# A change to a kernel

A Trainium2 kernel in raw Bass. Each change is traced through the code before it is run; then its result is given, and at the end why.

## The inputs

From the reference program:

~~~python
D_MODEL = 1024
BATCH = 1
SEQ = 256
DEPTH = 1
HEAD_DIM = 64
N_HEADS_A = D_MODEL // (2 * HEAD_DIM)
N_HEADS_B = D_MODEL // (2 * HEAD_DIM)
WIDTH_A = N_HEADS_A * HEAD_DIM
WIDTH_B = N_HEADS_B * HEAD_DIM
MIX_WIDTH = WIDTH_A + WIDTH_B
N_IDX_HEADS = 8
IDX_DIM = 64
TOPK_MAX = 256
D_FF = 2816
N_BUCKETS = 32
MAX_DISTANCE = 128
SPARSE_BLOCK = 32
SB_BLOCK = 128
N_SUBLAYERS = 3
N_MOD = 3 * N_SUBLAYERS
EPS = 1e-6
IN_SIZES = [WIDTH_A, WIDTH_A, WIDTH_A, N_IDX_HEADS * IDX_DIM, IDX_DIM, N_IDX_HEADS,
            WIDTH_B, WIDTH_B, WIDTH_B]
IN_COLS = sum(IN_SIZES)
IN_SPLITS = list(np.cumsum(IN_SIZES)[:-1])
FOURIER_GROUPS = 4
FOURIER_WIDTH = D_MODEL // 2
FOURIER_GROUP_DIM = FOURIER_WIDTH // FOURIER_GROUPS
MLA_HEADS = 8
QK_NOPE_DIM = 64
QK_ROPE_DIM = 32
V_HEAD_DIM = (D_MODEL // 2) // MLA_HEADS
Q_LORA_RANK = 384
KV_LORA_RANK = 256
Q_BLOCK = 128
ROPE_THETA = 10000.0
NORM_EPS = 1e-6
N_ADA = 9
SPLIT_1 = FOURIER_WIDTH
SPLIT_2 = SPLIT_1 + Q_LORA_RANK
def setup_inputs(seed=0):
    out = dict(first_inputs(seed))
    for name, value in second_inputs(seed + 1).items():
        if name != "x":
            out[name + "_2"] = value
    return out
def setup_inputs(seed=0):
    import zlib
    import numpy as np
    out = dict(_drawn_inputs(seed))
    spreads = {}
    factors = {'g_out_a': 5.218,
     'g_out_b': 5.179,
     'ada_b_2': 4.914,
     'ffn1_norm_2': 8.0,
     'mix_norm_2': 8.0,
     'q_norm_2': 8.0,
     'w_q_up_2': 8.0,
     'kv_norm_2': 8.0,
     'w_kv_up_2': 3.713,
     'w_mla_out_2': 3.765,
     'ffn2_norm_2': 55.033,
     'final_norm_2': 8.753}
    for name, (base, spread) in spreads.items():
        noise = np.random.default_rng([zlib.crc32(name.encode()), seed]).standard_normal(out[name].shape)
        drawn = base * np.exp(spread * noise) if base else spread * noise
        out[name] = __import__('jax').numpy.asarray(drawn.astype(out[name].dtype))
    for name, factor in factors.items():
        out[name] = (out[name] * factor).astype(out[name].dtype)
    return out
~~~

## The kernel

This version passes the check below. Parts that the changes do not touch are left out, as marked.

~~~python
import itertools
from contextlib import ExitStack
import concourse.bass as bass
from concourse import mybir
F32 = mybir.dt.float32
F32R = mybir.dt.float32r
I32 = mybir.dt.int32
ALU = mybir.AluOpType
ACT = mybir.ActivationFunctionType
AX = mybir.AxisListType
P = 128
D = 1024
S = 256
T = S // P
KD = D // P
# ... lines 16 to 18 left out
NB = 512
PIECE = 2048
LO_CUT = 1408
OUT_CUT = 704
H = 8
HALF = H // 2
DH = 64
Q = 32
CAUSAL = 384
# ... lines 28 to 42 left out
def program(nc, a, out):
    ctx = ExitStack()
    with ctx:
        def sb(name, shape, dt=F32):
            return ctx.enter_context(nc.sbuf_tensor(name, shape, dt))
        def sem(name):
            return ctx.enter_context(nc.semaphore(name))
# ... lines 50 to 55 left out
        nT_hi, nT_lo = nT_both[:, :, 0, :], nT_both[:, :, 1, :]
# ... lines 57 to 74 left out
        ident = sb("ident", [P, P])
        ones = sb("ones", [P, P])
# ... lines 77 to 79 left out
        mod_col = sb("mod_col", [P, 6, 2, KD])
        c_in = sb("c_in", [P, 2, KD])
        c_act = sb("c_act", [P, 2, KD])
# ... lines 83 to 90 left out
        ps = ctx.enter_context(nc.psum_tensor("ps", [P, 8, NB], F32))
# ... lines 92 to 113 left out
        first_at = [slots[0:8], slots[8:10] + slots[0:6]]
# ... lines 115 to 153 left out
        raw_loaded = [sem(f"raw_loaded{s}") for s in range(4)]
        hi_ready = [sem(f"hi_ready{s}") for s in range(4)]
        lo_ready = [sem(f"lo_ready{s}") for s in range(4)]
        w_used = [sem(f"w_used{s}") for s in range(4)]
        small_loaded = sem("small_loaded")
        rel_loaded = sem("rel_loaded")
        x_loaded = sem("x_loaded")
# ... lines 161 to 163 left out
        c_ready = sem("c_ready")
        vec_tr = sem("vec_tr")
        vec_ready = sem("vec_ready")
        toe_mm = sem("toe_mm")
        toe_sb = sem("toe_sb")
# ... lines 169 to 175 stand in the diff
        ada_done = [sem(f"ada_done{s}") for s in range(2)]
        pick_ready = sem("pick_ready")
        folded = sem("folded")
        fold_mm = sem("fold_mm")
        gate_vecs = sem("gate_vecs")
# ... lines 181 to 187 stand in the diff
        y_ready = sem("y_ready")
        gated_first = sem("gated_first")
        n_tr = sem("n_tr")
# ... lines 191 to 193 left out
        n_hi = sem("n_hi")
        n_lo = sem("n_lo")
# ... lines 196 to 201 left out
        gate_mm, g_rest, g_sum, u_rest, u_sum = map(sem, ["gate_mm", "g_rest", "g_sum", "u_rest", "u_sum"])
        row_mm, row_silu, row_tr = map(sem, ["row_mm", "row_silu", "row_tr"])
# ... lines 204 to 208 left out
        ki_ready, ki_tr, kiT_ready = map(sem, ["ki_ready", "ki_tr", "kiT_ready"])
        kwT_out, kw_tr = map(sem, ["kwT_out", "kw_tr"])
        idx_mm, idx_relu, idx_acc = map(sem, ["idx_mm", "idx_relu", "idx_acc"])
        score_causal, sel_ready, mask_ready = map(sem, ["score_causal", "sel_ready", "mask_ready"])
        z_mm, z_out, z_abs, z_ln, u_ready, u_masked = map(sem, ["z_mm", "z_out", "z_abs", "z_ln", "u_ready", "u_masked"])
        r_mm, r_out, loga_ready, a_exp, a_masked, ob_mm, ob_out = map(
            sem, ["r_mm", "r_out", "loga_ready", "a_exp", "a_masked", "ob_mm", "ob_out"])
        l_mm, l_out, lmax_ready, p_exp, p_tr, pT_out, oa_mm, oa_out = map(
            sem, ["l_mm", "l_out", "lmax_ready", "p_exp", "p_tr", "pT_out", "oa_mm", "oa_out"])
        osq_done = sem("osq_done")
        pT_dve = sem("pT_dve")
# ... lines 220 to 226 stand in the diff
        qkT_odd = sem("qkT_odd")
        ya_out, yb_out = map(sem, ["ya_out", "yb_out"])
        s_mm, smax_ready, s_exp, s_scaled, s_tr, sT_out, om_mm = map(
            sem, ["s_mm", "smax_ready", "s_exp", "s_scaled", "s_tr", "sT_out", "om_mm"])
        om_split_hi, om_split_lo = map(sem, ["om_split_hi", "om_split_lo"])
        top_found, top_taken, o_ready, ob_ready = map(sem, ["top_found", "top_taken", "o_ready", "ob_ready"])
# ... lines 233 to 242 left out
        ffn_w = {
            "F0": (a["w_ffn_gate"][0, 0], a["w_ffn_up"][0, 0], a["w_ffn_down"][0, 0]),
            "F1": (a["w_ffn_gate"][0, 1], a["w_ffn_up"][0, 1], a["w_ffn_down"][0, 1]),
            "F2": (a["ffn1_w_gate_2"][0], a["ffn1_w_up_2"][0], a["ffn1_w_down_2"][0]),
            "F3": (a["ffn2_w_gate_2"][0], a["ffn2_w_up_2"][0], a["ffn2_w_down_2"][0]),
        }
        NORM = {"F0": 0, "M1": 1, "F1": 2, "F2": 3, "M2": 4, "F3": 5, "end": 6}
        w1, w2 = a["w_ada"][0], a["ada_w_2"][0]
        ada_steps = {
            "F0": [(w1, 2 * D, 3 * D, 0), (w1, 5 * D, 3 * D, 0)],
            "F1": [(w1, 8 * D, D, 0), (w2, 0, 3 * D, 1)],
# ... lines 254 to 260 stand in the diff
            "F1": [(ADA, 1, 0, 3), (ADA + D, 1, 1, 3)],
            "F2": [(0, 1, 3, 4), (D, 1, 4, 4)],
            "F2 late": [(ADA, 1, 6, 5), (ADA + D, 1, 7, 5)],
        }
        fold_gates = {"F0": [0], "F0 late": [1], "F1": [0, 1], "F2 late": [0], "F3": [0]}
        b1, b2 = a["b_ada"][0], a["ada_b_2"][0]
        gates = {
            "F0": [(0, b1[2 * D:3 * D], 0, a["g_post"][0, 0], 0.5), (ADA, b1[5 * D:6 * D], 1, a["g_post"][0, 1], 1.0)],
            "F1": [(0, b1[8 * D:9 * D], 0, a["g_post"][0, 2], 0.5), (ADA + 2 * D, b2[2 * D:3 * D], 0, None, 0.5)],
            "F2": [(2 * D, b2[5 * D:6 * D], 1, None, 1.0)],
            "F3": [(0, b2[8 * D:9 * D], 0, None, 0.5)],
        }
        n_gates = {"F0": 0, "F1": 2, "F2": 4, "F3": 5}
# ... lines 274 to 290 stand in the diff
        w_out = a["w_out"][0].rearrange("(k p) n -> p k n", p=P)
        w_out2 = a["w_out_2"][0].rearrange("(k p) n -> p k n", p=P)
        GROUPS1 = [("vb", 3144), ("qi", 1536), ("qb", 2120), ("kb", 2632), ("ka", 512), ("qa", 0), ("va", 1024)]
# ... lines 294 to 302 left out
        for stage, after in AFTER.items():
# ... lines 304 to 309 left out
        PAIRS = KD // 2
        ON_ACT = [(0, 0, 0), (0, 1, 0), (0, 1, 1), (1, 0, 0), (1, 0, 1), (1, 1, 0), (1, 1, 1)]
        ALL_PAIRS = [(t, p) for t in range(T) for p in range(PAIRS)]
        HALF_PAIRS = [(t, 2 * half + p) for half in range(2) for t in range(T) for p in range(2)]
        NORMS = ["F0", "M1", "O1", "F1", "F2", "M2", "O2", "F3"]
        TRB = {"F0": 0, "M1": 8, "O1": 16, "F1": 20, "F2": 28, "M2": 36, "O2": 44, "F3": 48}
        def pairs_of(f):
# ... lines 317 to 323 stand in the diff
                return [(j, i) for j in range(4) for i in range(2)]
            return [(t, pair, i) for t, pair in pairs_of(f) for i in range(2) if (t, pair, i) not in on_act(f)]
        def pair_count(f, t, pair):
            return TRB[f] + pairs_of(f).index((t, pair)) + 1
        def acts_to(f):
            return sum(len(on_act(g)) for g in NORMS[:NORMS.index(f)])
        def n_base(f):
            return sum(len(on_dve(g)) for g in NORMS[:NORMS.index(f)])
# ... lines 332 to 338 left out
        def h_parts(f):
            return (NC + 1) * FFN.index(f)
        def squares(f, t):
            return 1 + t if f == "F0" else T + 4 * (NORM[f] - 1) + 2 * t + 2
        def raw(s, n=PIECE):
            return e_raw[:, 0:n] if s == SLOT_E else w_raw[:, s, 0:n]
        def hi(s, n=PIECE):
            return e_hi[:, 0:n] if s == SLOT_E else w_hi[:, s, 0:n]
        def lo(s, n=PIECE):
# ... lines 348 to 361 stand in the diff
                e.wait_ge(s, v)
        def gate_up(f, half, c):
            first = isinstance(c, int) and c == 0
            if half:
                if first:
                    return FIRST_B[f], B0[f] if FIRST_B[f] == SLOT_B else D0[f]
                return SLOT_B, c + (B0[f] if FIRST_B[f] == SLOT_B else B0[f] - 1)
            if first:
                return SLOT_E, E0[f]
            return SLOT_A, c + (A0[f] - 1)
# ... lines 372 to 402 left out
        def used(e, piece):
            e.wait_ge(w_used[piece[0]], piece[1] + 1)
# ... lines 405 to 414 left out
        def rms_ready(e, name):
            e.wait_ge(rms_done, RMS.index(name) + 1)
# ... lines 417 to 419 left out
        def probs_ready(e, h):
            if h in PT_DVE:
                e.wait_ge(pT_dve, PT_DVE.index(h) + 1)
            else:
                e.wait_ge(pT_out, [g for g in range(H) if g not in PT_DVE].index(h) + 1)
# ... lines 425 to 431 left out
        def _(sp):
            def raw_free(s, use):
                wait(sp, lo_ready[s], use)
                settle(use)
            def settle(v):
                if not isinstance(v, int):
                    sp.sem_inc(sp_settled, 1)
            def load(s, use, parts):
                raw_free(s, use)
                for dst, src in parts:
                    sp.dma_start(dst, src).then_inc(raw_loaded[s], 16)
# ... lines 443 to 447 left out
            def load_gu(f, half, c):
                wg, wu, _ = ffn_w[f]
                s, use = gate_up(f, half, c)
                dst = raw(s).rearrange("p (k g n) -> p k g n", g=2, n=FC)
                raw_free(s, use)
                for g, w in enumerate((wg, wu)):
                    src = w.rearrange("(k p) n -> p k n", p=P)[:, 4 * half:4 * half + 4, bass.ds(c * FC, FC)]
                    sp.dma_start(dst[:, :, g, :], src).then_inc(raw_loaded[s], 16)
            def load_down(f, c):
# ... lines 457 to 460 left out
                for j in range(2):
                    sp.dma_start(dst[:, j], src[:, bass.ds(c * 2 + j, 1), :].rearrange("p a n -> p (a n)")
                                 if not isinstance(c, int) else src[:, c * 2 + j, :]).then_inc(raw_loaded[s], 16)
            def load_ada(f, half, j):
                if half >= len(ada_steps[f]):
                    return
                w, c0, n, _ = ada_steps[f][half]
                src = w.rearrange("(p j) n -> p j n", j=KD)
                wait(sp, ada_done[half], j + n_ada[f])
                settle(j)
                sp.dma_start(ada_raw[:, half, 0:n], src[:, bass.ds(j, 1), c0:c0 + n].rearrange("p a n -> p (a n)")
# ... lines 472 to 478 stand in the diff
                    load_gu(f, 1, 1)
                wait(sp, h_done, 2 * NORM[f])
                def chunk(c):
# ... lines 482 to 484 left out
                    load_gu(f, 0, c + 1)
# ... lines 486 to 500 left out
                if f == "F0":
                    sp.wait_ge(vec_tr, 1)
                else:
                    sp.wait_ge(gate_small, n_gates[f])
                if f == "F0":
                    sp.dma_start(gki[:], a["g_kidx"].broadcast_to([P, DH])).then_inc(small_loaded, 16)
                    sp.dma_start(freq[:], a["inv_freq"].broadcast_to([P, 16])).then_inc(small_loaded, 16)
                    sp.dma_start(pos_i[:], a["positions_2"].rearrange("a (t p) -> p (a t)", p=P), allow_slow_non_contiguous=True)\
                        .then_inc(small_loaded, 16)
                for i, (_, b, _, post, _) in enumerate(gates[f]):
                    sp.dma_start(gate_in[:, 0, i, :], b.rearrange("(r q) -> r q", q=Q)).then_inc(gate_vecs, 16)
                    if post is not None:
                        sp.dma_start(gate_in[:, 1, i, :], post.rearrange("(r q) -> r q", q=Q)).then_inc(gate_vecs, 16)
# ... lines 514 to 520 left out
            def load_first(half, j):
                dst = first_at[half][j].rearrange("p (m n) -> p m n", n=NB)
                cols = src[:, j, 0:2 * D].rearrange("p (m n) -> p m n", n=D)[:, :, half * NB:(half + 1) * NB]
                sp.dma_start(dst, cols).then_inc(first_loaded[j], 16)
            for j in range(4):
                load_first(0, j)
            for t in range(T):
                sp.dma_start(x_res[:, t, :], a["x"][0, t * P:(t + 1) * P, :]).then_inc(x_loaded, 16)
# ... lines 529 to 543 stand in the diff
            def group1(g, half):
                load_k4(*piece1(half, g), w_in, 4 * half, GROUPS1[g][1], NB)
            wkv = a["w_kv_up_2"][0].rearrange("(k p) n -> p k n", p=P)
            def load2(name):
                s, use = piece2(name)
                if name == "kv_up":
                    dst = raw(s).rearrange("p (k n) -> p k n", n=D)
# ... lines 551 to 568 left out
            for i in range(1, len(GROUPS1)):
                for half in (1, 0):
                    group1(i, half)
                if i == KI + 1:
                    sp.wait_ge(n_lo, TRB["M1"] + 2 * PAIRS)
                    pitch, rows = H * CAUSAL, P // H
                    for p0 in range(0, P, rows):
                        skew = bass.AP(toe_dram.tensor, toe_dram.offset + P - 1 - p0, [[pitch - 1, rows], [CAUSAL, H], [1, S]])
                        sp.dma_start(bias[p0:p0 + rows, :, :], skew).then_inc(bias_loaded, 16)
            for h, n in ((1, 0), (1, 1), (0, 0), (0, 1)):
                load_k4(*out1[h, n], w_out, 4 * h, n * NB, NB)
            sp.wait_ge(oa_mm, 1)
# ... lines 581 to 586 left out
            sp.wait_ge(h_done, 2 * NORM["M2"])
            sp.dma_start(dft[:], a["dft_s"].rearrange("(k p) n -> p k n", p=P)).then_inc(dft_loaded, 16)
            sp.dma_start(dftd[:], a["dft_d"].rearrange("p (k n) -> p k n", n=P)).then_inc(dft_loaded, 16)
            for name in ORDER2[4:]:
                load2(name)
                if name == "out 0 1":
                    sp.wait_ge(om_mm, H // 2)
                    load_gu("F3", 0, 0)
            load_gu("F3", 1, 0)
            nothing = lambda: None
# ... lines 597 to 603 stand in the diff
            sp.wait_ge(out_stored, 16 * T)
        @block.gpsimd
        def _(pool):
            pool.memset(ones[:], 1.0).then_inc(pool_step, 1)
            pool.memset(minus_half[:], -0.5).then_inc(pool_step, 1)
            pool.wait_ge(pool_step, 2)
            pool.affine_select(out=ident[:], in_=ones[:], compare_op=ALU.is_equal, fill=0.0, base=0,
# ... lines 611 to 613 left out
            def rms(name, dst, ss, s, v, more=None):
                pool.wait_ge(s, v)
                if more is None:
                    pool.tensor_scalar(ss, ss, EPS, None, ALU.add).then_inc(pool_step, 1)
                else:
                    pool.tensor_scalar(ss, ss, more, EPS, ALU.add, ALU.add).then_inc(pool_step, 1)
# ... lines 620 to 683 left out
        def _(act):
            copy = lambda o, i: act.activation(o, i, ACT.Copy)
            def split_hi(s, use, n=PIECE):
                act.wait_ge(raw_loaded[s], use * 32 + 32)
                wait(act, w_used[s], use)
                copy(hi(s, n), raw(s, n)).then_inc(hi_ready[s], 1)
# ... lines 690 to 699 left out
            def norm_hi(f, t, pairs):
                for j in pairs:
                    cols = slice(t * P, (t + 1) * P)
                    mine = [i for i in range(2) if (t, j, i) in on_act(f)]
                    if mine:
                        act.wait_ge(n_tr, pair_count(f, t, j))
                        for i in mine:
                            k = 2 * j + i
                            act.activation(nT[:, k, cols], norm_at(f, t, j, i), ACT.Identity,
                                           scale=mod_col[:, NORM[f], 0, k:k + 1], bias=mod_col[:, NORM[f], 1, k:k + 1]).then_inc(n_act, 1)
                    cols_ready(act, f, t, j)
                    copy(nT_hi[:, 2 * j:2 * j + 2, cols], nT[:, 2 * j:2 * j + 2, cols]).then_inc(n_hi, 1)
# ... lines 712 to 743 left out
            def body(f, c, extra=None):
# ... lines 745 to 755 left out
                if wide(f, c):
                    act.wait_ge(gate_mm, wide_at(f, c))
                    act.wait_ge(h_ready, c + i)
                    copy(sil[:], ps[:, 0:2, S:2 * S]).then_inc(g_rest, 1)
# ... lines 760 to 763 left out
                    copy(h_act[:], ps[:, 2:4, S:2 * S]).then_inc(u_rest, 1)
# ... lines 765 to 771 left out
            def row_silu_out(f):
                i = FFN.index(f)
                act.wait_ge(row_mm, STAGES.index(f) + 1)
# ... lines 775 to 777 left out
            def ffn(f, next_e=None, next_b=None, n=PIECE):
# ... lines 779 to 787 left out
                act.wait_ge(h_ready, NC * (FFN.index(f) + 1))
                for j in range(2):
                    copy(nT_hi[:, j, :], h_act[:, j, :]).then_inc(ht_hi, 1)
                if next_b:
                    split_hi(*next_b, n)
            def load_c(i):
                act.dma_start(c_in[:, i, :], a[("c", "c_2")[i]].rearrange("a (p j) -> (a p) j", j=KD)).then_inc(c_loaded, 16)
            def silu_c(i):
                act.wait_ge(c_loaded, 16 * i + 16)
                act.activation(c_act[:, i], c_in[:, i], ACT.Silu).then_inc(c_ready, 1)
# ... lines 798 to 804 left out
            )):
                at = 0
                for name, n in rows:
                    v = a[name]
                    v = v.rearrange("a b n -> (a b n)") if len(v.shape) == 3 else v.rearrange("a n -> (a n)")
                    act.dma_start(vec_rows[at:at + n, blk, :], v.rearrange("(r q) -> r q", q=P)).then_inc(small_loaded, 16)
                    at += n
            load_c(1)
            act.wait_ge(toe_mm, 1)
            copy(toe_rows, ps[:, 0, 0:CAUSAL]).then_inc(toe_sb, 1)
            for t in range(T):
                norm_square("F0", t)
            silu_c(1)
# ... lines 818 to 833 stand in the diff
                used(act, piece1(0, g))
                for b in range(2):
                    copy(qkT[:, i, 2 * b:2 * b + 2, :],
                         ps[:, 2 * (g % 2) + b, :].rearrange("p (k n) -> p k n", n=S)).then_inc(grp_out, 1)
            def row_group(g, i):
                used(act, piece1(0 if g else 1, g))
                for t in range(T):
                    copy(v_row[:, i, t, :], ps[:, 2 * (g % 2) + t, :]).then_inc(grp_out, 1)
# ... lines 842 to 1017 left out
        def _(dve):
            steps = [0]
            def link(ins):
                steps[0] += 1
                ins.then_inc(dve_step, 1)
                dve.wait_ge(dve_step, steps[0])
            def split_lo(s, use, n=PIECE):
                dve.wait_ge(hi_ready[s], use + 1)
                dve.tensor_tensor(lo(s, n), raw(s, n), hi(s, n).bitcast(F32), ALU.subtract).then_inc(lo_ready[s], 1)
# ... lines 1027 to 1036 left out
            def norm_cols(f, t, pair):
                cols = mod_col[:, NORM[f]]
                dve.wait_ge(n_tr, pair_count(f, t, pair))
                for i in range(2):
                    if (t, pair, i) in on_act(f):
                        continue
                    k = 2 * pair + i
                    dve.tensor_scalar(nT[:, k, t * P:(t + 1) * P], norm_at(f, t, pair, i),
                                      cols[:, 0, k:k + 1], cols[:, 1, k:k + 1], ALU.mult, ALU.add).then_inc(n_ready, 1)
            def norm_lo(f, t, pair):
                k, c = slice(2 * pair, 2 * pair + 2), slice(t * P, (t + 1) * P)
                dve.wait_ge(n_hi, pair_count(f, t, pair))
                dve.tensor_tensor(nT_lo[:, k, c], nT[:, k, c], nT_hi[:, k, c].bitcast(F32), ALU.subtract).then_inc(n_lo, 1)
# ... lines 1050 to 1061 left out
            def mods_out(f):
                dve.wait_ge(fold_mm, FOLDS.index(f) + 1)
                for i, (_, blk, m, r) in enumerate(fold_cols.get(f, [])):
                    kind = 1 if m % 3 == 0 else 0
                    for a in range(P // Q):
                        rows = slice(a * Q, (a + 1) * Q)
# ... lines 1068 to 1074 left out
            def gate_out(group, i):
                f = group.split()[0]
                _, _, _, post, factor = gates[f][i]
# ... lines 1078 to 1089 left out
            def ada(f, half, j):
                if half >= len(ada_steps[f]):
                    return
                _, _, n, blk = ada_steps[f][half]
# ... lines 1094 to 1147 left out
            def ffn(f, next_e=None):
# ... lines 1149 to 1162 left out
                for j in range(2):
                    dve.wait_ge(ht_hi, NC + h_parts(f) + j)
                    dve.tensor_tensor(nT_lo[:, j, :], h_act[:, j, :], nT_hi[:, j, :].bitcast(F32), ALU.subtract).then_inc(ht_lo, 1)
# ... lines 1166 to 1174 left out
            def updated(stage, t, n):
                v = slice(n * NB, (n + 1) * NB)
                if stage in POST:
                    ins = dve.scalar_tensor_tensor(x_res[:, t, v], y_row[:, t, v], stat[:, 10 + t:11 + t], x_res[:, t, v],
                                                   ALU.mult, ALU.add)
                else:
                    ins = dve.tensor_tensor(x_res[:, t, v], x_res[:, t, v], y_row[:, t, v], ALU.add)
# ... lines 1182 to 1193 left out
            def second_residual(stage, between):
                dve.wait_ge(gated_first, STAGES.index(stage) + 1)
# ... lines 1196 to 1206 left out
            def boundary(stage, next_b=None):
# ... lines 1208 to 1210 left out
                residual(stage)
                if next_b:
                    lo_rest(next_b[0], LO_CUT)
# ... lines 1214 to 1220 stand in the diff
                    link(gated(stage, 1, 0))
                    updated(stage, 1, 0)
                    dve.wait_ge(h_half, 2 * NORM[f])
                    dve.tensor_tensor(gained_x(1, 0, NB), x_res[:, 1, n0], last_gain[:, n0], ALU.mult).then_inc(gained, 1)
                    link(gated(stage, 1, 1))
# ... lines 1226 to 1248 left out
            def vectors():
                dve.wait_ge(vec_tr, 1)
                for b in range(2):
                    dve.tensor_copy(vec_col[:, b, 0:VECS[b]], ps[:, 7, b * P:b * P + VECS[b]]).then_inc(vec_ready, 1)
# ... lines 1253 to 1259 left out
            dve.wait_ge(c_ready, 1)
            first_sums = first_acc.rearrange("p m n -> p (m n)")
            def first_rows(half, js):
                for j in js:
                    dve.wait_ge(first_loaded[j], 16 * (half + 1))
                    row, c = first_at[half][j], c_act[:, 0, j:j + 1]
# ... lines 1266 to 1275 stand in the diff
                k = slice(4 * half, 4 * half + 4)
                group = f"first {half}"
                dve.wait_ge(fold_mm, FOLDS.index(group) + 1)
                for g in range(P // Q):
                    rows = slice(g * Q, (g + 1) * Q)
                    last = dve.tensor_tensor(mod_col[rows, 0, 1::-1, k],
                                             ps[rows, fold_bank(group), g:Q:P // Q].rearrange("p (m k) -> p m k", k=4),
                                             vec_col[rows, 0, 0:2 * KD].rearrange("p (m k) -> p m k", k=KD)[:, :, k], ALU.add)
# ... lines 1284 to 1321 stand in the diff
            split_lo(*piece1(1, 1))
            used(dve, ki_piece)
            dve.tensor_copy(kwT, ps[0:72, 4, 0:S]).then_inc(kwT_out, 1)
            split_lo(*piece1(0, 1))
            dve.wait_ge(kw_tr, 1)
            for t in range(T):
                link(dve.tensor_copy(kw_row[:, t, :], ps[:, 5, t * 72:t * 72 + 72]))
                link(dve.tensor_scalar(wi[:, t * H:(t + 1) * H], kw_row[:, t, 64:72], (H * DH) ** -0.5, None, ALU.mult))
            link(dve.scalar_tensor_tensor(ki2[:, :, 0:DH], kw_row[:, :, 0:DH], 1.0 / DH, kw_row[:, :, 0:DH], ALU.mult, ALU.mult))
            dve.tensor_reduce(stat[:, 12:14], ki2[:, :, 0:DH], AX.X, ALU.add).then_inc(ki_sq, 1)
# ... lines 1332 to 1345 left out
            for h in range(H):
                dve.wait_ge(idx_relu, h + 1)
                for t in (1, 0):
# ... lines 1349 to 1352 left out
                    else:
                        dve.wait_ge(idx_acc, 2 * h)
                        dve.scalar_tensor_tensor(score[:, cols], relu[:, h % 4, cols], w, score[:, cols],
                                                 ALU.mult, ALU.add).then_inc(idx_acc, 1)
# ... lines 1357 to 1635 left out
        def _(pe):
# ... lines 1637 to 1640 left out
            def weights(s, use):
                pe.wait_ge(lo_ready[s], use + 1)
            def norm_transposes(f, t, pairs=range(PAIRS)):
                for pair in pairs:
                    if f != "F0" and t == 0:
                        if pair < 2:
                            pe.wait_ge(y_ready, 4 * NORM[f] + pair + 1)
                    elif pair % 2 == 0:
                        pe.wait_ge(y_ready, 4 * NORM[f] + 2 * t + pair // 2 + 1)
                    b = norm_bank(f, t, pair)
                    if f != "F0" and t and b in (4, 5):
                        cols_ready(pe, f, 0, b - 4)
                    for i in range(2):
                        k = 2 * pair + i
                        last = pe.transpose(norm_at(f, t, pair, i), y_row[:, t, k * P:(k + 1) * P], ident[:])
                    last.then_inc(n_tr, 1)
# ... lines 1657 to 1659 left out
            def row_group(s, out_banks, n, first_norm=None, k_at=None, nk=4, x=None, start=None, stop=None, tiles=range(T), ks=None):
                for k in ks or range(nk):
                    kk = k_at + k
                    norm_waits(first_norm, tiles, kk)
                    for t in tiles:
                        xh, xl = x or (nT_hi, nT_lo)
                        last = mm3(out_banks[t], xh[:, kk, t * P:(t + 1) * P], xl[:, kk, t * P:(t + 1) * P],
                                   hi(s)[:, k * n:(k + 1) * n], lo(s)[:, k * n:(k + 1) * n],
                                   start=(k == 0 and bool(start)), stop=(k == nk - 1 and bool(stop)))
                return last
# ... lines 1670 to 1686 left out
            def gate_up_half(f, half, c, mid=None, each=None):
                s, use = gate_up(f, half, c)
                weights(s, use)
                if not wide(f, c):
                    col_group(s, half, 2 if isinstance(c, int) and c == 1 else 0, mid=mid, mid_at=2, each=each).then_inc(w_used[s], 1)
                    return
                for blocks in ((range(2), range(2, 4)) if half else (range(4),)):
                    for k, i in itertools.product(range(4), blocks):
                        cols = slice(k * NB + i * P, k * NB + (i + 1) * P)
                        pe.matmul(ps[:, i, :], hi(s)[:, cols], nT_both[:, 4 * half + k].rearrange("p a n -> p (a n)"),
                                  start=(half == 0 and k == 0), stop=False, skip_group_check=True)
                    for k in range(4):
                        kk = 4 * half + k
                        for i in blocks:
                            cols = slice(k * NB + i * P, k * NB + (i + 1) * P)
                            last = pe.matmul(ps[:, i, 0:S], lo(s)[:, cols], nT_hi[:, kk, :], start=False, stop=(kk == KD - 1),
                                             skip_group_check=True)
                    if half and blocks[0] == 0:
                        last.then_inc(gate_mm, 1)
                last.then_inc(w_used[s], 1)
# ... lines 1707 to 1755 left out
            def last_tile(pieces):
                for n in range(2):
                    for (s, use), (xh, xl), is_last in zip(pieces, ((hT_hi, hT_lo), (nT_hi, nT_lo)), (False, True)):
# ... lines 1759 to 1761 left out
                        if n:
                            last.then_inc(w_used[s], 1)
                    if n == 0:
                        last.then_inc(out_bank, 1)
            def first_tile(f, s, o, n, half, pairs):
                for pair in pairs:
                    blocks = [(2 * pair + i, slice((2 * pair + i - 4 * half) * n, (2 * pair + i - 4 * half + 1) * n)) for i in range(2)]
                    pe.wait_ge(n_hi, pair_count(f, 0, pair))
# ... lines 1770 to 1772 left out
                    pe.wait_ge(n_lo, pair_count(f, 0, pair))
# ... lines 1774 to 1776 left out
            def first_rows(f, pieces, n, banks):
                for t in range(T):
                    if t == 0:
                        norm_transposes(f, t)
                    for half, (s, use) in enumerate(pieces):
                        weights(s, use)
                        o = [ps[:, b, 0:n] for b in banks]
                        if t:
                            row_group(s, o, n, f, 4 * half, start=(half == 0), stop=(half == 1), tiles=(t,)).then_inc(w_used[s], 1)
                            continue
                        if half:
                            first_tile(f, s, o[0], n, 1, [2])
                            norm_transposes(f, 1)
                        last = first_tile(f, s, o[0], n, half, [3] if half else [0, 1])
                    if t == 0:
                        last.then_inc(row_mm, 1)
            def row_transposes(f):
                pe.wait_ge(h_ready, NC * FFN.index(f) + 1)
# ... lines 1795 to 1798 left out
            def sum_folds(f):
                pe.wait_ge(folded, folded_to(f))
                n = len(fold_cols.get(f, []))
                if n:
                    last = pe.matmul(ps[:, fold_bank(f), 0:n * Q], pick,
# ... lines 1804 to 1806 left out
                last.then_inc(fold_mm, 1)
            def first_fold(half):
# ... lines 1809 to 1846 stand in the diff
                if f == "F0":
                    opening()
                else:
                    first_rows(f, [gate_up(f, half, 0) for half in range(2)], NB, [row_bank(f, t) for t in range(T)])
                    body(f, 1, mid=lambda: row_transposes(f))
                with pe.Fori(2, NC - 2) as c:
                    body(f, c)
# ... lines 1854 to 1876 stand in the diff
            def group_half(g, half, mid=None):
                s, use = piece1(half, g)
                weights(s, use)
                col_group(s, half, 2 * (g % 2), None, 1 if g >= KI else 0, mid).then_inc(w_used[s], 1)
            def value_half(g, half):
                s, use = piece1(half, g)
                weights(s, use)
                row_group(s, [ps[:, 2 * (g % 2) + t, :] for t in range(T)], NB, None, 4 * half,
                          start=(half == 1), stop=(half == 0)).then_inc(w_used[s], 1)
# ... lines 1886 to 1892 left out
            last.then_inc(w_used[ki_piece[0]], 1)
# ... lines 1894 to 1910 left out
            for h in range(H):
# ... lines 1912 to 1916 left out
                pe.matmul(ps[:, 4 + h % 4, S:CAUSAL], q[:, 0:P], k[:, 0:P], start=True, stop=True,
                          skip_group_check=True).then_inc(idx_mm, 1)
# ... lines 1919 to 1925 left out
            for h in range(H):
# ... lines 1927 to 1932 left out
                pe.matmul(ps[:, 4 + h % 4, S:CAUSAL], k[:, P:S], q[:, P:S], start=True, stop=True,
                          skip_group_check=True).then_inc(z_mm, 1)
# ... lines 1935 to 1938 left out
            for h in range(H):
# ... lines 1940 to 1947 left out
                pe.matmul(b[:, P:S], ones[:], e_sb[:, h, S:CAUSAL], start=False, stop=True,
                          skip_group_check=True).then_inc(r_mm, 1)
            def logits(heads):
                for h in heads:
# ... lines 1952 to 1957 left out
                    pe.matmul(ps[:, 4 + h % 4, S:CAUSAL], q[:, 0:P], k[:, 0:P], start=True, stop=True,
                              skip_group_check=True).then_inc(l_mm, 1)
# ... lines 1960 to 2223 left out
~~~

## The check

Each version is built for the chip and then run in the instruction-level simulator with its race detector on. The run must end, and the outputs must be finite and agree with the reference within bounds. A version can fail by a data race, a semaphore race, a deadlock, NaN or inf, wrong values, a read of memory that it has not written, or a refusal by the build. The simulator fills memory that was never written with NaN and refuses most reads of bytes that still belong to an earlier tile.

## Change 1, to the kernel above

~~~diff
--- before.py
+++ after.py
@@ -169,7 +169,8 @@
         toe_stored = sem("toe_stored")
         bias_loaded = sem("bias_loaded")
         rel_ready = sem("rel_ready")
-        first_sum, first_mods = map(sem, ["first_sum", "first_mods"])
+        first_sum, first_mods, first_hi, first_lo = map(
+            sem, ["first_sum", "first_mods", "first_hi", "first_lo"])
         gained = sem("gained")
         first_loaded = [sem(f"first_loaded{i}") for i in range(KD)]
         ada_loaded = [sem(f"ada_loaded{s}") for s in range(2)]
@@ -181,7 +182,6 @@
         gate_small = sem("gate_small")
         gate_stored = sem("gate_stored")
         gate_loaded = [sem(f"gate_loaded{s}") for s in range(2)]
-        last_loaded = sem("last_loaded")
         sq_done = sem("sq_done")
         ki_sq = sem("ki_sq")
         rms_done = sem("rms_done")
@@ -220,7 +220,7 @@
         q_scaled = sem("q_scaled")
         dft_loaded, cu_mm, cu_out, f_mm, f_sin, f_out, f_hi, f_lo = map(
             sem, ["dft_loaded", "cu_mm", "cu_out", "f_mm", "f_sin", "f_out", "f_hi", "f_lo"])
-        trig_arg, trig_done, trig_ready = map(sem, ["trig_arg", "trig_done", "trig_ready"])
+        trig_arg, trig_done = map(sem, ["trig_arg", "trig_done"])
         lat_sq, lat_ready, lat_tr, lat_out, lat_hi, lat_lo = map(
             sem, ["lat_sq", "lat_ready", "lat_tr", "lat_out", "lat_hi", "lat_lo"])
         up_out, qk_ready, qk_tr, qkT_out = map(sem, ["up_out", "qk_ready", "qk_tr", "qkT_out"])
@@ -254,7 +254,7 @@
             "F2": [(w2, 3 * D, 3 * D, 1), (w2, 6 * D, 2 * D, 1)],
             "F3": [(w2, 8 * D, D, 1)],
         }
-        FOLDS = ["first 0", "rows 1", "first 1", "F0", "F0 late", "F1", "F2", "F2 late", "F3"]
+        FOLDS = ["first 0", "rows 0", "first 1", "rows 1", "F0", "F0 late", "F1", "F2", "F2 late", "F3"]
         fold_cols = {
             "F0": [(D, 0, 3, 1), (2 * D, 0, 4, 1)],
             "F0 late": [(4 * D, 0, 6, 2), (5 * D, 0, 7, 2)],
@@ -274,17 +274,16 @@
         n_vecs = {"F0": 4, "F1": 7, "F2": 8, "F3": 9}
         gate_uses = {"F0": (0, 1), "M1": (1, 1), "F1": (0, 2), "F2": (0, 3), "M2": (1, 2), "F3": (0, 4)}
         def fold_bank(group):
-            if group in FOLDS[:3]:
-                return (1, 4, 5)[FOLDS.index(group)]
+            if group in FOLDS[:4]:
+                return (0, 1, 5, 4)[FOLDS.index(group)]
             return 7 if group.endswith("late") else 3
         def gate_bank(group):
             return 6 if group.endswith("late") else 2
         n_ada = {"F0": 0, "F1": 8, "F2": 16, "F3": 24}
-        ON_DVE = [[0, 1, 2, 3, 4, 5, 6, 7], [0, 1, 4, 5, 6, 7]]
-        ON_PE = [2, 3]
+        ON_DVE = [0, 1, 2, 3]
+        ON_PE = [4, 5, 6, 7]
         def folded_to(group):
-            i = FOLDS.index(group)
-            return i + 1 if i == 0 else i
+            return len([g for g in FOLDS[:FOLDS.index(group) + 1] if not g.startswith("rows")])
         gain_at = {1: (0, 80), 2: (0, 88), 3: (1, 72), 4: (1, 80), 5: (1, 88)}
         w_in = a["w_in"][0].rearrange("(k p) n -> p k n", p=P)
         w_in2 = a["w_in_2"][0].rearrange("(k p) n -> p k n", p=P)
@@ -317,7 +316,7 @@
             return HALF_PAIRS if f == "F0" else ALL_PAIRS
         def on_act(f):
             if f == "F0":
-                return [(t, pair, i) for t, pair in HALF_PAIRS[:6] for i in range(2)]
+                return [(0, pair, i) for pair in (0, 2) for i in range(2)]
             return [] if f in ("O1", "O2") else ON_ACT
         def on_dve(f):
             if f in ("O1", "O2"):
@@ -348,14 +347,14 @@
             return e_lo[:, 0:n] if s == SLOT_E else w_lo[:, s, 0:n]
         def norm_bank(f, t, pair):
             if f == "F0":
-                return 4 + t + 2 * (pair // 2)
+                return ((2, 5, 4, 6), (5, 3, 7, 7))[t][pair]
             if f in ("F1", "F3"):
                 return ((4, 5, 6, 7), (2, 3, 4, 5))[t][pair]
             return ((4, 5, 2, 3), (6, 7, 4, 5))[t][pair]
         def norm_at(f, t, pair, i):
             if f != "F0" and (t, pair, i) == (0, 0, 1):
                 return ps[:, 1, 0:P]
-            at = (2 * (pair % 2) if f == "F0" else 0) + i
+            at = (2 if f == "F0" and (t, pair) in ((1, 0), (0, 2), (1, 3)) else 0) + i
             return ps[:, norm_bank(f, t, pair), at * P:(at + 1) * P]
         def wait(e, s, v):
             if not (isinstance(v, int) and v <= 0):
@@ -472,7 +471,7 @@
                              if not isinstance(j, int) else src[:, j, c0:c0 + n]).then_inc(ada_loaded[half], 16)
             def ffn_loads(f, next_e, next_b):
                 if f == "F0":
-                    sp.wait_ge(first_sum, KD + len(ON_DVE[1]))
+                    sp.wait_ge(first_sum, 2 * len(ON_DVE))
                     sp.wait_ge(fold_mm, FOLDS.index("rows 1") + 1)
                 else:
                     load_gu(f, 0, 1)
@@ -529,15 +528,19 @@
             for j in range(4, KD):
                 load_first(0, j)
             load_gu("F0", 0, 0)
+            load_gu("F0", 0, 1)
+            for j in range(2):
+                load_first(1, j)
             sp.wait_ge(toe_sb, 1)
             sp.dma_start(toe_dram.rearrange("(p n) -> p n", p=P), toe_rows).then_inc(toe_stored, 16)
-            for j in range(KD):
-                sp.wait_ge(first_sum, j + 1)
+            for j in range(2, KD):
+                if j - 2 in ON_DVE:
+                    sp.wait_ge(first_sum, j - 1)
+                else:
+                    sp.wait_ge(fold_mm, FOLDS.index("rows 0") + 1)
                 load_first(1, j)
-                if j == 1:
-                    load_gu("F0", 0, 1)
             load_gu("F0", 1, 0)
-            sp.wait_ge(first_sum, KD + 2)
+            sp.wait_ge(first_sum, len(ON_DVE) + 2)
             load_gu("F0", 1, 1)
             load_down("F0", 0)
             load_gu("F0", 0, 2)
@@ -597,7 +600,7 @@
             ffn_loads("F3", nothing, nothing)
             sp.wait_ge(lo_ready[SLOT_E], E0["F3"] + 1)
             sp.dma_start(last_gain, a["final_norm_2"].rearrange("(a n) -> a n", a=1).broadcast_to([P, D]))\
-                .then_inc(last_loaded, 16)
+                .then_inc(x_loaded, 16)
             for t in range(T):
                 sp.wait_ge(y_ready, 24 + 2 * t + 1)
                 sp.dma_start(out[0, t * P:(t + 1) * P, :], y_row[:, t, :]).then_inc(out_stored, 16)
@@ -818,16 +821,16 @@
             for t in range(T):
                 rms_ready(act, f"F0 {t}")
                 act.activation(y_row[:, t, :], x_res[:, t, :], ACT.Copy, scale=stat[:, 8 + t:9 + t]).then_inc(y_ready, 2)
-            split_hi(*gate_up("F0", 0, 0))
             for half in range(2):
+                s, use = gate_up("F0", half, 0)
                 act.wait_ge(first_mods, half + 1)
-                for t in range(T):
-                    if half and t:
-                        split_hi(*gate_up("F0", 1, 1))
-                    norm_hi("F0", t, range(2 * half, 2 * half + 2))
-                if half == 0:
-                    split_hi(*gate_up("F0", 0, 1))
-                    split_hi(*gate_up("F0", 1, 0))
+                norm_hi("F0", 0, [2 * half])
+                act.wait_ge(raw_loaded[s], use * 32 + 32)
+                copy(hi(s)[:, 0:D], raw(s)[:, 0:D]).then_inc(first_hi, 1)
+                norm_hi("F0", 0, [2 * half + 1])
+                copy(hi(s)[:, D:PIECE], raw(s)[:, D:PIECE]).then_inc(hi_ready[s], 1)
+                norm_hi("F0", 1, [2 * half, 2 * half + 1])
+                split_hi(*gate_up("F0", half, 1))
             ffn("F0", piece1(0, 0), piece1(1, 0))
             boundary("F0")
             def transposed_group(g, i):
@@ -1214,7 +1217,7 @@
                 if f != "end":
                     gated(stage, 1, 0).then_inc(gated_first, 1)
                 if f == "end":
-                    dve.wait_ge(last_loaded, 16)
+                    dve.wait_ge(x_loaded, 16 * T + 16)
                     dve.wait_ge(h_done, 2 * NORM[f] - 1)
                     dve.tensor_tensor(gained_x(0, 0, D), x_res[:, 0, :], last_gain, ALU.mult).then_inc(gained, 1)
                     n0, n1 = slice(0, NB), slice(NB, D)
@@ -1266,10 +1269,10 @@
                     if j == 0:
                         dve.tensor_scalar(first_sums, row, c, None, ALU.mult).then_inc(first_sum, 1)
                         continue
-                    dve.wait_ge(first_sum, KD * half + ON_DVE[half].index(j))
+                    dve.wait_ge(first_sum, len(ON_DVE) * half + j)
                     dve.scalar_tensor_tensor(first_sums, row, c, first_sums, ALU.mult, ALU.add).then_inc(first_sum, 1)
             def first_fold(half):
-                dve.wait_ge(first_sum, KD * half + len(ON_DVE[half]))
+                dve.wait_ge(first_sum, len(ON_DVE) * (half + 1))
                 dve.tensor_reduce(folds[:, half, :], first_sums.rearrange("p (r q) -> p r q", q=Q), AX.X, ALU.add,
                                   apply_transpose=True).then_inc(folded, 1)
             def first_folded(half):
@@ -1284,38 +1287,40 @@
                 link(last)
             def first_out(half):
                 k = slice(4 * half, 4 * half + 4)
-                if half:
-                    link(dve.tensor_tensor(mod_col[:, 0, 1::-1, k], mod_col[:, 0, 1::-1, k],
-                                           ps[:, fold_bank("rows 1"), 0:KD].rearrange("p (m k) -> p m k", k=4), ALU.add))
+                dve.wait_ge(fold_mm, FOLDS.index(f"rows {half}") + 1)
+                link(dve.tensor_tensor(mod_col[:, 0, 1::-1, k], mod_col[:, 0, 1::-1, k],
+                                       ps[:, fold_bank(f"rows {half}"), 0:KD].rearrange("p (m k) -> p m k", k=4), ALU.add))
                 dve.scalar_tensor_tensor(mod_col[:, 0, 0, k], mod_col[:, 0, 0, k], 1.0,
                                          vec_col[:, 0, 72 + 4 * half:76 + 4 * half], ALU.add, ALU.mult).then_inc(first_mods, 1)
-            first_rows(0, range(0, 6))
+            def first_split(half):
+                s, use = gate_up("F0", half, 0)
+                a, b = 2 * half, 2 * half + 1
+                dve.wait_ge(first_mods, half + 1)
+                norm_cols("F0", 0, b)
+                norm_cols("F0", 1, a)
+                norm_lo("F0", 0, a)
+                norm_cols("F0", 1, b)
+                dve.wait_ge(first_hi, half + 1)
+                dve.tensor_tensor(lo(s)[:, 0:D], raw(s)[:, 0:D], hi(s)[:, 0:D].bitcast(F32), ALU.subtract).then_inc(first_lo, 1)
+                norm_lo("F0", 0, b)
+                dve.wait_ge(hi_ready[s], use + 1)
+                dve.tensor_tensor(lo(s)[:, D:PIECE], raw(s)[:, D:PIECE], hi(s)[:, D:PIECE].bitcast(F32), ALU.subtract)\
+                    .then_inc(lo_ready[s], 1)
+                norm_lo("F0", 1, a)
+                norm_lo("F0", 1, b)
+                split_lo(*gate_up("F0", half, 1))
+            first_rows(0, ON_DVE)
+            first_fold(0)
             vectors()
             dve.wait_ge(vec_ready, 2)
-            first_rows(0, range(6, KD))
-            first_fold(0)
             first_folded(0)
             first_out(0)
-            split_lo(*gate_up("F0", 0, 0))
-            norm_lo("F0", 0, 0)
-            first_rows(1, [0])
-            norm_lo("F0", 0, 1)
-            first_rows(1, [1])
-            norm_lo("F0", 1, 0)
-            norm_lo("F0", 1, 1)
-            split_lo(*gate_up("F0", 0, 1))
-            first_rows(1, ON_DVE[1][2:])
+            first_split(0)
+            first_rows(1, ON_DVE)
             first_fold(1)
             first_folded(1)
             first_out(1)
-            split_lo(*gate_up("F0", 1, 0))
-            dve.wait_ge(first_mods, 2)
-            for pair in (2, 3):
-                norm_lo("F0", 0, pair)
-                norm_cols("F0", 1, pair)
-            for pair in (2, 3):
-                norm_lo("F0", 1, pair)
-            split_lo(*gate_up("F0", 1, 1))
+            first_split(1)
             ffn("F0", piece1(0, 0))
             boundary("F0", piece1(1, 0))
             split_lo(*ki_piece, KD * 72)
@@ -1809,38 +1814,55 @@
                 group = f"first {half}"
                 pe.wait_ge(folded, folded_to(group))
                 pe.matmul(ps[:, fold_bank(group), 0:Q], pick, folds[:, half, :], start=True, stop=True).then_inc(fold_mm, 1)
+            def first_row(half, j):
+                pe.wait_ge(first_loaded[j], 16 * (half + 1))
+                for k in range(KD):
+                    last = pe.matmul(ps[:, fold_bank(f"rows {half}"), k:k + 1], first_at[half][j][:, k * P:(k + 1) * P],
+                                     c_act[:, 0, j:j + 1], start=(j == ON_PE[0] and k == 0), stop=(j == ON_PE[-1]),
+                                     skip_group_check=True)
+                    if k == KD - 1 and j == ON_PE[-1]:
+                        last.then_inc(fold_mm, 1)
+                    yield
             def first_row_sums():
-                for j in ON_PE:
-                    pe.wait_ge(first_loaded[j], 32)
-                    for k in range(KD):
-                        last = pe.matmul(ps[:, fold_bank("rows 1"), k:k + 1], first_at[1][j][:, k * P:(k + 1) * P],
-                                         c_act[:, 0, j:j + 1], start=(j == ON_PE[0] and k == 0), stop=(j == ON_PE[-1]),
-                                         skip_group_check=True)
-                        if j == ON_PE[-1] and k == KD - 1:
-                            last.then_inc(fold_mm, 1)
-                        yield
-                first_fold(1)
-                yield
+                for j in ON_PE[:-1]:
+                    yield from first_row(1, j)
             def opening():
-                o = [ps[:, t, :] for t in range(T)]
-                row_sums = first_row_sums()
+                row_sums, called = first_row_sums(), itertools.count()
+                def between():
+                    if next(called) >= 8:
+                        for _ in range(3):
+                            next(row_sums, None)
                 for half in range(2):
                     s, use = gate_up("F0", half, 0)
-                    weights(s, use)
-                    for t in range(T):
-                        for k in range(4):
-                            last = row_group(s, o, NB, "F0", 4 * half, start=(half == 0), stop=(half == 1), tiles=(t,), ks=[k])
-                            if half == 0 and t:
-                                if k == 3:
-                                    last.then_inc(w_used[s], 1)
-                                for _ in range(3):
-                                    next(row_sums)
-                        if half and t == 0:
-                            last.then_inc(row_mm, 1)
+                    o = [ps[:, t, :] for t in range(T)]
+                    for part in range(2):
+                        pair = 2 * half + part
+                        if part:
+                            pe.wait_ge(hi_ready[s], use + 1)
+                        else:
+                            pe.wait_ge(first_hi, half + 1)
+                        for x, ready in ((nT_hi, n_hi), (nT_lo, n_lo)):
+                            pe.wait_ge(ready, pair_count("F0", 0, pair))
+                            for k in (2 * part, 2 * part + 1):
+                                pe.matmul(o[0], x[:, 4 * half + k, 0:P], hi(s)[:, k * NB:(k + 1) * NB],
+                                          start=(half == 0 and k == 0 and ready is n_hi), stop=False, skip_group_check=True)
+                    for k in range(4):
+                        if k == 0:
+                            pe.wait_ge(first_lo, half + 1)
+                        if k == 2:
+                            weights(s, use)
+                        last = pe.matmul(o[0], nT_hi[:, 4 * half + k, 0:P], lo(s)[:, k * NB:(k + 1) * NB],
+                                         start=False, stop=(half == 1 and k == 3), skip_group_check=True)
+                    if half:
+                        last.then_inc(row_mm, 1)
+                    row_group(s, o, NB, "F0", 4 * half, start=(half == 0), stop=(half == 1), tiles=(1,)).then_inc(w_used[s], 1)
                     if half == 0:
-                        gate_up_half("F0", 0, 1, each=lambda: next(row_sums, None))
-                    else:
-                        last.then_inc(w_used[s], 1)
+                        gate_up_half("F0", 0, 1, each=between)
+                        for _ in row_sums:
+                            pass
+                        first_fold(1)
+                        for _ in first_row(1, ON_PE[-1]):
+                            pass
                 gate_up_half("F0", 1, 1, mid=lambda: row_transposes("F0"))
                 downs("F0", 1)
             def ffn(f):
@@ -1854,23 +1876,35 @@
                 body(f, NC - 2)
                 body(f, NC - 1, first=lambda: sum_folds(f))
                 last_downs(f)
+            def spin(bank, n):
+                for _ in range(n):
+                    pe.matmul(ps[:, bank, 0:P], ident[:], ones[:], start=True, stop=True, skip_group_check=True)
             pe.wait_ge(const_ready, 2)
             pe.wait_ge(rel_ready, 1)
             pe.matmul(ps[:, 0, 0:CAUSAL], rel_bc[0:BUCKETS].rearrange("p r h -> p (r h)"), onehot[0:BUCKETS, :],
                       start=True, stop=True).then_inc(toe_mm, 1)
+            spin(2, 12)
             pe.wait_ge(small_loaded, SMALL)
             for b in range(2):
                 last = pe.transpose(ps[:, 7, b * P:b * P + VECS[b]], vec_rows[0:VECS[b], b, :], ident[0:VECS[b], 0:VECS[b]])
             last.then_inc(vec_tr, 1)
             pe.wait_ge(pick_ready, 1)
             pe.wait_ge(toe_sb, 1)
-            for t in range(T):
-                norm_transposes("F0", t, range(2))
+            pe.wait_ge(c_ready, 1)
+            first_fold(0)
+            for j in ON_PE[:2]:
+                for _ in first_row(0, j):
+                    pass
+            norm_transposes("F0", 0, range(2))
+            for j in ON_PE[2:]:
+                for _ in first_row(0, j):
+                    pass
+            norm_transposes("F0", 1, range(2))
             norm_transposes("F0", 0, range(2, PAIRS))
-            first_fold(0)
             pe.wait_ge(vec_ready, 2)
             norm_transposes("F0", 1, range(2, PAIRS))
-            pe.wait_ge(c_ready, 1)
+            pe.wait_ge(first_mods, 1)
+            spin(0, 5)
             ffn("F0")
             def group_free(g):
                 wait(pe, grp_out, 2 * (g - 1))
~~~

### Trace

1. Hunks in order.
 - Semaphores: `first_hi`, `first_lo` added; `last_loaded`, `trig_ready` removed.
 - `FOLDS` gains "rows 0". `fold_bank` gives bank 0 to "first 0", 1 to "rows 0", 5 to "first 1", 4 to "rows 1".
 - `ON_DVE` = rows 0–3 and `ON_PE` = rows 4–7, in both halves; `folded_to` is rewritten.
 - `on_act("F0")` shrinks to pairs (0,0) and (0,2).
 - F0 norm banks become (2,5,4,6) for t=0 and (5,3,7,7) for t=1, with a 256-column offset for (1,0), (0,2), (1,3).
 - SP: waits for the half-1 row loads change; `load_gu("F0", 0, 1)` moves up; the last gain increments `x_loaded`.
 - ACT: the first chunk is split in two parts. DVE: `first_split` is new. PE: `first_row`, a new `opening`, `spin`, and a new order of transposes.

2. `fold_mm` counts. PE increments in the order `first_fold(0)` = 1, the last matmul of `first_row(0, 7)` = 2, `first_fold(1)` = 3, the last of `first_row(1, 7)` = 4. `FOLDS` places "first 0", "rows 0", "first 1", "rows 1" at 1, 2, 3, 4. "F0" then waits for 5, the next increment. `folded_to` gives 1, 2 and 3 for "first 0", "first 1" and "F0", matching `folded`.

3. `first_sum`. Half 0 raises it 1 to 4 and half 1 raises it 5 to 8. Row 1 of half 1 waits for 4+1 = 5; the folds wait for 4 and 8; SP waits for 8 in `ffn_loads`. Overwriting `first_sums` at half 1 follows the reduce: `folded` led to `fold_mm`, which DVE awaited.

4. Are the row slots reused too early? Half 1 puts row j≥2 into `slots[j-2]`. For j=2..5 SP waits `first_sum` ≥ j-1, so DVE row j-2 is done. For j=6,7 the earlier readers are PE rows 4,5, closed by `fold_mm` ≥ 2. Rows 0,1 use slots 8,9, not used in half 0; what else might share those bytes is in omitted lines. `load_gu("F0", 1, 0)` comes after all eight half-0 rows, and chunk (1,1) waits `first_sum` ≥ 6, past the readers of slots 8,9.

5. PE row sums. For "rows 0", only j=4, k=0 has start. It clears bank 1's bits, so columns 1–7 overwrite at j=4 and add at j=5..7. Intervening transposes write banks 2 and 5, leaving bank 1 alone. "rows 1" uses bank 4 columns 0–7, while pair (0,2) holds columns 256–511. The data survive, since start clears bits, and (0,2) is read only after `first_mods` 2, hence after `fold_mm` 4.

6. Transpose counts. PE issues (0,0),(0,1),(1,0),(1,1),(0,2),(0,3),(1,2),(1,3), exactly `HALF_PAIRS`. ACT's `n_hi` and DVE's `n_lo` keep that order. DVE's `norm_cols` order (0,1),(1,0),(1,1) follows `on_dve`. All these counts agree.

7. Could ACT and DVE wait on each other? ACT converts (0,0), raises `first_hi`, then needs DVE's columns of (0,1). DVE produces those columns before it waits for `n_hi` 1 or `first_hi`. ACT then raises `hi_ready`, on which DVE's second `lo` part waits. `split_lo` of chunk 1 precedes `first_rows(1, ...)`, so PE's `gate_up_half("F0", 0, 1)` can run before `first_fold(1)`. No cycle appears.

8. The split weights. Columns 0:1024 cover k=0,1 and are guarded by `first_hi`/`first_lo`; k=2,3 wait `hi_ready`/`lo_ready`. In bank 0 start is set once, at half 0, k=0, high part. Tile 1 starts bank 1 after DVE has read "rows 0". ACT's dropped `wait(act, w_used[s], use)` is empty if these are the slots' first uses; those constants are omitted.

9. `spin`. Both operands are constants behind `const_ready`. `spin(2, 12)` precedes the bank-2 transposes on the same engine. `spin(0, 5)` waits `first_mods` 1, after DVE's linked read of bank 0, and the real group then starts with start=True.

10. Last gain. Two x loads bring `x_loaded` to 32 and the gain brings 48. DVE waits 16*2+16 = 48, reachable only with all three.

11. PSUM sharing during the first half. Bank 5 holds (0,1) in columns 0–255 and (1,0) in columns 256–511. Does anything order PE's write of (1,0) against DVE's read of (0,1)? DVE runs `dve.wait_ge(first_mods, half + 1)` and then `norm_cols("F0", 0, b)` with b=1, waiting `n_tr` ≥ 2. `first_mods` 1 needs `fold_mm` 2. PE raises that at the end of `first_row(0, 7)`, before it issues `norm_transposes("F0", 1, range(2))`. That call waits only `y_ready` ≥ 3, from ACT. DVE never waits `n_tr` ≥ 3 before the (0,1) read, and PE has no wait on `n_ready` or `n_hi` there: the `cols_ready` guard has `f != "F0"`.

12. Do other semaphores close it? `vec_ready` comes earlier on DVE, and PE waits for it only later. PE's `first_mods` wait stands after all transposes. ACT issues both `y_ready` activations before it waits `first_mods`, which orders neither side. So after `fold_mm` 2, PE may write bank 5 for (1,0) while DVE performs its short chain and then reads bank 5. The columns differ, but the partitions are all 128. The Trainium skill's PSUM page says a TensorE write and a VectorE read in one bank and quadrant at once is a collision even at disjoint columns, to be guarded by bank × quadrant.

13. In the removed layout (0,0),(0,1) shared bank 4 and (1,0),(1,1) bank 5, and both tiles were transposed before `first_fold(0)`, so `fold_mm` 1 ordered every write before the reads. The new order takes that away. Timing could separate them: PE needs two transposes while DVE needs two linked operations first. That is a margin, not an order.

14. Remaining banks. ACT reads bank 2 and later bank 4; DVE reads 5, 3, 6, 7; the two never share one. Bank 7 takes (1,2) only after `vec_ready` 2. Bank 5 for "first 1" follows PE's `n_lo` waits of tile 1.

15. Weighing. Counts, values and slot reuse hold up. The one open place is bank 5, where the (1,0) transposes and the (0,1) column read have no semaphore between them. The forecast is a PSUM bank conflict reported as a race; a pass remains possible if the detector judges by actual overlap and the transposes finish first.

Verdict before the run: it fails with a data race (chance of passing: 42 in 100).

### Result

The version failed with a semaphore race.

~~~text
SemaphoreRace: SP (I-74) increments semaphore 135:first_loaded0 from 16 to 32 and is not ordered after DVE (I-1809)'s wait for it >= 16, which can be met by SP (I-60) (incremented it to 16) and also by this update: on hardware the wait may pass after either.
~~~

## Trying a fix

The message names SP's update of `first_loaded0` from 16 to 32, `load_first(1, 0)`, and DVE's wait for at least 16 in `first_rows(0, ON_DVE)`. The removed `sp.wait_ge(first_sum, j + 1)` ordered each second load behind DVE's wait on that row. The new loop `for j in range(2):` has no wait. Rows 2 to 5 slip too: `first_sum` ≥ `j - 1` proves row `j - 2` consumed, which frees the slot but says nothing of the wait on `first_loaded[j]`. Rows 6 and 7 are closed by `fold_mm` 2. The second increment must follow either the wait or the increments it counted. Waiting in `load_first` for the row's own 16 supplies the latter for every row and keeps the early prefetch, where `first_sum` would tie it to DVE.

~~~diff
--- before.py
+++ after.py
@@ -521,4 +521,6 @@
                 dst = first_at[half][j].rearrange("p (m n) -> p m n", n=NB)
                 cols = src[:, j, 0:2 * D].rearrange("p (m n) -> p m n", n=D)[:, :, half * NB:(half + 1) * NB]
+                if half:
+                    sp.wait_ge(first_loaded[j], 16)
                 sp.dma_start(dst, cols).then_inc(first_loaded[j], 16)
             for j in range(4):
~~~

Each half-1 load now follows the full 16 of its half-0 load, so no wait for 16 can be met by the second update. The half-0 loads are issued earlier and depend on nothing later, so no deadlock should arise, and no count changes. The main risk is bank 5, where steps 11 and 12 leave PE's (1,0) transposes and DVE's (0,1) read unordered; slot bytes in left-out lines weigh less. Chance of passing: 64 in 100.

The patched version failed with a data race.

~~~text
PsumBankConflict: PSUM bank conflict (core 0): DVE READ(ps) and the earlier PE WRITE(ps) both use PSUM bank 5, partitions 0-31, and nothing orders them: the earlier instruction is PE instruction #54 and engine DVE is only synchronized with PE instructions through #52. Two engines may not access one 2048-byte PSUM bank within the same 32-partition quadrant at the same time, reads included and whether or not their bytes overlap (here partitions 0-127 on PE and 0-127 on DVE): the bank is one single-ported RAM per partition and the hardware does not arbitrate. On trn2 the NEFF runs to completion and NRT reports TRAINIUM_NC_ERROR_TYPE_PSUM_COLLISION (NRT_EXEC_COMPLETED_WITH_ERR, code 1004), a colliding read can return corrupted data and a colliding Activation or DVE write is mostly dropped; measured for every pairing of a PE write, an Activation read or write and a DVE read or write in one block, clean across quadrants and across banks. Order the two with a semaphore wait, or put them on different banks. (neuron-cc's scheduler fences such pairs, in a pass concourse does not run; Tile seri
~~~

### A second try, on top of the first

The first fault is gone: the message no longer names `first_loaded`, and the PSUM bank conflict that it hid shows. DVE reads bank 5 while ordered only through PE instruction #52; PE's write is #54. This is the bank of steps 11 and 12: `norm_bank` puts (0,1) and (1,0) there. `first_mods` 1 rests on `fold_mm` 2, raised before the (1,0) transposes, and the read of (0,1) asks only `n_tr` 2. Different columns do not help. DVE must wait for `n_tr` 3. In half 1 pairs (1,2) and (1,3) share bank 7, but `fold_mm` 4 already follows both writes. One wait in `first_split` on `pair_count("F0", 1, a)` gives 3 and 7. A PE wait for DVE's read would instead tie the transposes to the modulation chain.

~~~diff
--- before.py
+++ after.py
@@ -1299,4 +1299,5 @@
                 a, b = 2 * half, 2 * half + 1
                 dve.wait_ge(first_mods, half + 1)
+                dve.wait_ge(n_tr, pair_count("F0", 1, a))
                 norm_cols("F0", 0, b)
                 norm_cols("F0", 1, a)
~~~

The (1,0) transposes now complete before DVE touches bank 5, and PE next writes that bank in `first_fold(1)`, after tile 1's `n_lo` waits. PE needs only `y_ready` 3 for them, which ACT raises before waiting for `first_mods`, so no cycle arises. In half 1 the wait for 7 is already met. Other printed banks look ordered. What remains is a fault in left-out lines or one later in the run. Chance of passing: 80 in 100.

The patched version passed the check.

The passing run confirms that both reported faults are gone; the patched version was not run on a chip. The patch cures them. In `load_first` it gives up overlap between a row's two loads, and SP's later work stands behind that arrival; for rows 6 and 7 `fold_mm` 2 already gave the order. In `first_split` the (0,1) read now waits for the (1,0) transposes; half 1's wait adds nothing. Moving (1,0) to another bank was untried. The second try's tile 1 waits before `first_fold(1)` stand in `norm_waits`, whose lines are left out; the printed `pe.wait_ge(folded, folded_to(group))` also puts that write behind DVE's reads of bank 5, since DVE raises `folded` to 2 only after `first_split(0)`.

## Why change 1 failed

Before the change, `sp.wait_ge(first_sum, j + 1)` preceded every half-1 load, and DVE alone read all eight half-0 rows.

The second run adds the bank rule: accesses by two engines to one bank and quadrant need an order, not a margin of time.

A run on the chip could give wrong results. The Trainium skill's DMA page says 16 SDMA engines finish independently, and that with two DMAs in flight on one semaphore the later one's early completions can fill the count, so stale data is read.

The trace in hindsight. Step 4 went wrong by omission. It answered only whether the slot's bytes are free, and for j=0,1 accepted slots 8,9 as unused and left it there. `load_first`'s `.then_inc(first_loaded[j], 16)` and the deleted `sp.wait_ge(first_sum, j + 1)` would have shown the gap. Step 15's claim that bank 5 is "the one open place" is therefore false. Step 14's "the two never share one" is also false, though harmlessly: `first_out(1)` on DVE reads "rows 1" in bank 4, where ACT later reads (0,2), and `first_mods` 2 orders the two reads.

The bank 5 finding of steps 11–13 was right. The first message said nothing about it, and the run after the first patch reported it. The patched version orders DVE's (0,1) read after the (1,0) transposes.

To carry over. When a change moves a DMA earlier, check besides its destination bytes that the next increment of its completion semaphore is ordered after every wait on the lower value, or after the increments which that wait counted; here the waits on `first_sum`, which proved only an earlier row consumed, showed neither. When it moves PSUM writes, check the order again by bank and quadrant, not by column.
